# A change to a kernel

A Trainium2 kernel in raw Bass. Each change is traced through the code before it is run; then its result is given, and at the end why.

## The inputs

From the reference program:

~~~python
D_MODEL = 1024
BATCH = 1
SEQ = 1024
DEPTH = 2
GRID_W = 64
CTX_LEN = 256
HEAD_DIM = 64
GROUP_HEADS = 4
GROUP_WIDTH = GROUP_HEADS * HEAD_DIM
N_MIXERS = 4
MIX_WIDTH = N_MIXERS * GROUP_WIDTH
KV_HEADS = 2
KV_GROUPS = GROUP_HEADS // KV_HEADS
KV_WIDTH = KV_HEADS * HEAD_DIM
GDN_CONV = 3
GDN_CHUNK = 64
HGRN_CHUNK = 16
Q_BLOCK = 128
WINDOW = 128
ROPE_THETA = 10000.0
D_FF = 2816
FFN_CONV = 3
N_MOD = 6
EPS = 1e-6
NEG = -1e30
F32 = jnp.float32
IN_SIZES = (
    3 * GROUP_WIDTH,
    GROUP_WIDTH,
    2 * GROUP_HEADS,
    2 * GROUP_HEADS,
    GROUP_WIDTH,
    2 * KV_WIDTH,
    GROUP_WIDTH,
    2 * KV_WIDTH,
    GROUP_WIDTH,
    2 * GROUP_WIDTH,
    GROUP_WIDTH,
    GROUP_WIDTH,
)
IN_WIDTH = sum(IN_SIZES)
kernel_name = 'hybrid_parallel_heads_dit_block'
_drawn_inputs = setup_inputs
def setup_inputs(seed: int = 0) -> dict:
    key = jax.random.key(seed)
    ks = jax.random.split(key, 25)
    def normal(k, shape, scale):
        return jax.random.normal(k, shape, F32) * scale
    def gain(k, shape):
        return 1.0 + 0.05 * jax.random.normal(k, shape, F32)
    dt = jnp.exp(jax.random.uniform(ks[14], (DEPTH, 2, GROUP_HEADS), F32, math.log(1e-3), math.log(1e-1)))
    return {
        'x': normal(ks[0], (BATCH, SEQ, D_MODEL), 1.0),
        'c': normal(ks[1], (BATCH, D_MODEL), 1.0),
        'ctx': normal(ks[2], (BATCH, CTX_LEN, D_MODEL), 1.0),
        'c_ctx': normal(ks[3], (D_MODEL,), 1.0),
        'ada_w': normal(ks[4], (DEPTH, D_MODEL, N_MOD * D_MODEL), D_MODEL ** -0.5),
        'ada_b': normal(ks[5], (DEPTH, N_MOD * D_MODEL), 0.02),
        'norm_pre_mix': gain(ks[6], (DEPTH, D_MODEL)),
        'norm_post_mix': gain(ks[7], (DEPTH, D_MODEL)),
        'norm_pre_ffn': gain(ks[8], (DEPTH, D_MODEL)),
        'norm_post_ffn': gain(ks[9], (DEPTH, D_MODEL)),
        'w_in': normal(ks[10], (DEPTH, D_MODEL, IN_WIDTH), D_MODEL ** -0.5),
        'w_out': normal(ks[11], (DEPTH, MIX_WIDTH, D_MODEL), MIX_WIDTH ** -0.5),
        'gdn_conv_w': normal(ks[12], (DEPTH, GDN_CONV, 3 * GROUP_WIDTH), GDN_CONV ** -0.5),
        'gdn_a_log': jnp.log(jax.random.uniform(ks[13], (DEPTH, 2, GROUP_HEADS), F32, 1.0, 16.0)),
        'gdn_dt_bias': dt + jnp.log(-jnp.expm1(-dt)),
        'gdn_norm': gain(ks[15], (DEPTH, HEAD_DIM)),
        'attn_q_norm': gain(ks[16], (DEPTH, HEAD_DIM)),
        'attn_k_norm': gain(ks[17], (DEPTH, HEAD_DIM)),
        'swa_sink': normal(ks[18], (DEPTH, GROUP_HEADS), 0.5),
        'hgrn_lb_raw': normal(ks[19], (DEPTH, 2, GROUP_WIDTH), 0.5),
        'hgrn_norm': gain(ks[20], (DEPTH, HEAD_DIM)),
        'ffn_w_up': normal(ks[21], (DEPTH, D_MODEL, 2 * D_FF), D_MODEL ** -0.5),
        'ffn_conv_w': normal(ks[22], (DEPTH, FFN_CONV, 2 * D_FF), FFN_CONV ** -0.5),
        'ffn_conv_b': normal(ks[23], (DEPTH, 2 * D_FF), 0.02),
        'ffn_w_down': normal(ks[24], (DEPTH, D_FF, D_MODEL), D_FF ** -0.5),
    }
def setup_inputs(seed=0):
    import zlib
    import numpy as np
    out = dict(_drawn_inputs(seed))
    spreads = {}
    factors = {'gdn_norm': 2.953,
     'attn_q_norm': 8.0,
     'attn_k_norm': 8.0,
     'swa_sink': 59.076,
     'hgrn_lb_raw': 7.213,
     'hgrn_norm': 2.904,
     'ffn_conv_b': 4.096}
    for name, (base, spread) in spreads.items():
        noise = np.random.default_rng([zlib.crc32(name.encode()), seed]).standard_normal(out[name].shape)
        drawn = base * np.exp(spread * noise) if base else spread * noise
        out[name] = jnp.asarray(drawn.astype(out[name].dtype))
    for name, factor in factors.items():
        out[name] = (out[name] * factor).astype(out[name].dtype)
    return out
~~~

## The kernel

This version passes the check below. Parts that the changes do not touch are left out, as marked.

~~~python
from contextlib import ExitStack
import numpy as np
import concourse.bass as bass
from concourse import mybir
ALU = mybir.AluOpType
ACT = mybir.ActivationFunctionType
F32 = mybir.dt.float32
F32R = mybir.dt.float32r
U32 = mybir.dt.uint32
BF16 = mybir.dt.bfloat16
AX_X = mybir.AxisListType.X
P = 128
D_MODEL = 1024
SEQ = 1024
# ... lines 15 to 19 left out
KD = D_MODEL // P
NT = T // P
D_FF = 2816
KF = D_FF // P
FG = 2
N_FG = KF // FG
# ... lines 26 to 38 left out
V_GCONV = V_POST_FFN + KD
# ... lines 40 to 48 left out
V_SINK = V_LB + DEPTH * 4
# ... lines 50 to 63 left out
PAIRS = 6
# ... lines 65 to 104 left out
class Chip:
# ... lines 106 to 114 left out
    def sb(self, stack, name, shape, dt=F32, side=None):
        return stack.enter_context(self.nc.sbuf_tensor(f"{name}_{self.count}", shape, dt, side=side))
    def twin(self, stack, name, shape):
        whole = self.sb(stack, name, shape)
        offset = self.nc.sbuf_base - 4 * int(np.prod(shape[1:]))
        return whole, self.nc.alloc_sbuf_tensor_at(f"{name}_rest_{self.count}", shape, F32R, offset=offset)
    def banks(self, stack, name, n):
        return stack.enter_context(self.nc.psum_tensor(f"{name}_{self.count}", [P, n * 512], F32))
    def sem(self, stack, name):
        return stack.enter_context(self.nc.semaphore(f"{name}_{self.count}"))
# ... lines 125 to 144 left out
        self.sem, self.base = sem, 0
    def at(self, n):
        return self.base + n
# ... lines 148 to 219 left out
    act.activation(out, sums, ACT.Ln, scale=1.0 / width, bias=k.eps[:, 0:1]).then_inc(own, 1)
    act.wait_ge(own, 1)
    act.sem_inc(own, -1)
    act.activation(out, out, ACT.Exp, scale=-0.5).then_inc(own, 1)
# ... lines 224 to 226 left out
    def __init__(self, k, st, n, m_shift, m_scale, sq, acc, r, ps, spill=None, ada=None):
        self.k, self.n, self.m_shift, self.m_scale = k, n, m_shift, m_scale
        self.sq, self.acc, self.r, self.ps, self.spill, self.ada = sq, acc, r, ps, spill, ada
# ... lines 230 to 277 left out
        k, n, acc, r, own = self.k, self.n, self.acc, self.r, self.own_v
# ... lines 279 to 337 left out
        for lo, w in SEGS:
# ... lines 339 to 342 left out
def split_products(pe, ps, w, rhs, n_k, n, ready=None):
    for t in range(n_k):
        if ready is not None:
            pe.wait_ge(ready[t % 2], 1)
            pe.sem_inc(ready[t % 2], -1)
        for i, (a, b) in enumerate(((0, 0), (1, 0), (0, 1))):
            for lo, width in SEGS:
                if lo < n:
                    mm = pe.matmul(ps[:, lo:lo + width], w[a][:, t, :], rhs[b][:, t, lo:lo + width],
                                   start=(t == 0 and i == 0), stop=(t == n_k - 1 and i == 2))
    return mm
# ... lines 354 to 356 left out
        raw, w_lo = k.twin(st, "w_raw", [P, 2, KD, P])
        out = k.sb(st, "rows", [P, 2, T])
        sq, acc = k.sb(st, "sq", [P, 2, T]), k.sb(st, "acc", [P, T])
        ps = [k.banks(st, f"ps{s}", 3) for s in range(2)]
        w_in, w_free, hi_dve, w_pe = (k.sems(st, s, 2) for s in ("w_in", "w_free", "hi_dve", "w_pe"))
        ps_full, ps_free = k.sems(st, "ps_full", 2), k.sems(st, "ps_free", 2)
# ... lines 363 to 508 left out
def residual_phase(k, y, x, n, m_gate, reload=None):
    with k.phase() as st:
# ... lines 511 to 513 left out
        ps = k.banks(st, "ps", 3)
# ... lines 515 to 605 left out
def rows_phase(k, jobs, trig=None):
    with k.phase() as st:
        raw = k.sb(st, "raw", [P, 2, T])
# ... lines 609 to 611 left out
        ps = [k.banks(st, f"ps{s}", 3) for s in range(2)]
# ... lines 613 to 626 left out
        def scalar_front(act, s, job):
            act.wait_ge(raw_in[s], 16)
            act.sem_inc(raw_in[s], -16)
            if job.taps is not None:
                act.activation(job.dest, raw[:, s, :], ACT.Copy,
                               scale=k.vec(V_GCONV + 6 + job.taps)).then_inc(own_a, 1)
# ... lines 633 to 652 left out
        def scalar_back(act, s, job):
            if job.width is not None:
# ... lines 655 to 658 left out
                act.activation(r[:, s, :], ps[s][:, 0:T], ACT.Sqrt, scale=1.0 / job.width,
                               bias=k.eps[:, 0:1]).then_inc(own_a, 1)
# ... lines 661 to 772 left out
def gate_phase(k, pairs, oT_tile, z_tile, gain_col, n):
    with k.phase() as st:
# ... lines 775 to 777 left out
        ps = [k.banks(st, f"ps{s}", 3) for s in range(2)]
# ... lines 779 to 888 left out
def gdn_rows_phase(k, qkv):
    with k.phase() as st:
        raw = k.sb(st, "raw", [P, 3, T])
        sq = k.sb(st, "sq", [P, 2, T])
        ps = [k.banks(st, f"ps{s}", 3) for s in range(2)]
# ... lines 894 to 971 left out
def gdn_mixer_phase(k, qkv, bg_rows, out, with_ctx):
    with k.phase() as st:
# ... lines 974 to 984 left out
        last = [bg_rows[:, 2 * P * d:2 * P * (d + 1)].rearrange("q (r a f) -> q r a f", r=2, a=2) for d in range(2)]
# ... lines 986 to 994 left out
        after = k.sb(st, "after", [P, 2, NT, H])
# ... lines 996 to 1071 left out
        with k.nc.Block() as block:
            @block.tensor
            def _(pe):
                def prologue():
# ... lines 1076 to 1079 left out
                    for n in range(batches):
# ... lines 1081 to 1091 left out
                        else:
                            src = 4 if n < 10 else 2
# ... lines 1094 to 1116 left out
                def sums(f):
# ... lines 1118 to 1377 left out
            def _(act):
# ... lines 1379 to 1441 left out
                def key_solve(i):
# ... lines 1443 to 1447 left out
                    act.activation(wtn[:, :, :, :].rearrange("q d a t -> q (d a t)"), DT[:, :], ACT.Copy,
                                   scale=-1.0).then_inc(w_copied.sem, 1)
# ... lines 1450 to 1727 left out
def hgrn_mixer_phase(k, o, with_ctx):
    with k.phase() as st:
# ... lines 1730 to 1732 left out
        raw = k.sb(st, "raw", [P, 2, T])
# ... lines 1734 to 1813 left out
        with k.nc.Block() as block:
# ... lines 1815 to 1828 left out
            def _(act):
# ... lines 1830 to 1846 left out
                def gather(a, l):
                    for g in both:
                        first = 10 * g
# ... lines 1850 to 1860 left out
                def widest(a):
                    for g, (c0, w) in enumerate(groups):
                        wait_products(act, a, PAIRS - 1, g)
                        wait_read(act, "lv", a, PAIRS - 2, g)
                        src = place_of("lv", a, PAIRS - 1, g)[:, :].rearrange("q (p y) -> q p y", p=2)[:, :, 0:w * HD]\
                            .rearrange("q p (c m) -> q p c m", m=HD)
                        for r in both:
                            for x in both:
                                keys = slice(HD * r + 32 * x, HD * r + 32 * x + 32)
                                cols = slice(32 * (1 - x), 32 * (1 - x) + 32)
# ... lines 1871 to 1896 left out
            def _(dve):
# ... lines 1898 to 1922 left out
                def scale_queries(a, l, g):
                    first, last = 10 * g, min(10 * g + 10, 2 * blocks)
# ... lines 1925 to 1963 left out
                def output(a):
                    for g, (c0, w) in enumerate(groups):
                        dve.wait_ge(out_done.sem, out_done.at(2 * a + g + 1))
                        place = o[:, a, c0 * P:(c0 + w) * P].rearrange("q (c r m) -> q r c m", r=2, m=HD)
                        src = place_of("out", a, g)[:, :].rearrange("q (r y) -> q r y", r=2)[:, :, 0:w * HD]\
# ... lines 1969 to 2010 left out
            def _(pool):
                def scale(a, l, g):
                    first, last = 10 * g, 10 * g + 10
# ... lines 2014 to 2160 left out
def attention_rows_phase(k, tiles, normed, table, QA, QB, KA, KB, VO):
    with k.phase() as st:
        rot = k.sb(st, "rot", [P, 2, SEQ])
        ps = [k.banks(st, f"ps{s}", 3) for s in range(2)]
        ps_rot = k.banks(st, "ps_rot", 2)
        raw = [k.oT[:, i, :] for i in (0, 1, 4, 5)]
# ... lines 2167 to 2180 left out
        with k.nc.Block() as block:
# ... lines 2182 to 2229 left out
            def _(dve):
# ... lines 2231 to 2244 left out
                for g in range(2):
                    dve.tensor_tensor(KA[far_rows[g], g, :], raw[0][own_rows[g], :],
                                      KA[own_rows[g], g, :].bitcast(F32), ALU.subtract).then_inc(lo_dve.sem, 1)
                rope(2)
                for x in range(2):
                    dve.wait_ge(hi_done.sem, hi_done.at(3 + 2 * x))
                    dve.tensor_tensor(QB[own_rows[0], x, :], raw[1 + x][own_rows[0], :],
                                      QA[own_rows[0], x, :].bitcast(F32), ALU.subtract).then_inc(lo_dve.sem, 1)
                dve.wait_ge(lo_dve.sem, lo_dve.at(4))
            @block.gpsimd
            def _(pool):
# ... lines 2256 to 2267 left out
                for j in range(3):
                    pool.wait_ge(rot_done.sem, rot_done.at(j + 1))
                    pool.tensor_tensor(raw[j][:, 0:SEQ], raw[j][:, 0:SEQ], cos, ALU.mult).then_inc(cos_done.sem, 1)
                pool.wait_ge(cos_done.sem, cos_done.at(3))
                for x in range(2):
                    pool.wait_ge(hi_done.sem, hi_done.at(4 + 2 * x))
                    pool.tensor_tensor(QB[own_rows[1], 2 + x, :], raw[1 + x][own_rows[1], :],
                                       QA[own_rows[1], 2 + x, :].bitcast(F32), ALU.subtract).then_inc(lo_pool.sem, 1)
                pool.wait_ge(lo_pool.sem, lo_pool.at(2))
            @block.tensor
            def _(pe):
                def sums(j):
# ... lines 2280 to 2320 left out
        self.g, self.heads, self.first, self.width = g, heads, first, width
# ... lines 2322 to 2354 left out
def attention_phase(k, QA, QB, KA, KB, VO, oT_tile, window, table, with_ctx):
    with k.phase() as st:
# ... lines 2357 to 2372 left out
        scale = HD ** -0.5
# ... lines 2374 to 2391 left out
        with k.nc.Block() as block:
            @block.tensor
            def _(pe):
# ... lines 2395 to 2420 left out
                def products(n, i):
# ... lines 2422 to 2426 left out
                    for key, h, q, w, at, out, bands in blocks[n].units[i]:
                        cols = slice(key * P, (key + 1) * P)
# ... lines 2429 to 2467 left out
            def _(act):
# ... lines 2469 to 2476 left out
                def rows(n):
# ... lines 2478 to 2483 left out
                    if window:
                        if n >= 3:
                            act.wait_ge(den_done.sem, den_done.at(n - 2))
                        for e, h in enumerate(b.heads):
                            at = slice(e * b.width, (e + 1) * b.width)
                            ins = act.activation(sinks[HD:P, n % 3, at], mrow[o:o + HD, at], ACT.Exp,
                                                 scale=scale, bias=k.vecs[o:o + HD, V_SINK + h:V_SINK + h + 1])
# ... lines 2491 to 2508 left out
            def _(dve):
# ... lines 2510 to 2526 left out
                def rows(n):
# ... lines 2528 to 2533 left out
                    dve.tensor_tensor(place, mrow[o + 32:o + HD, 0:512].rearrange("p (a f) -> p a f", f=b.width),
                                      place.bitcast(F32), ALU.subtract).then_inc(mlo_done.sem, 1)
                def output(n):
                    b = blocks[n]
                    dve.wait_ge(pv_done.sem, pv_done.at(first_unit[n + 1]))
                    if window:
                        dve.wait_ge(sink_done.sem, sink_done.at(n + 1))
                        dve.tensor_tensor(share[:, n % 2, :], outs[n % 2][HD:P, 0:512], sinks[HD:P, n % 3, :],
                                          ALU.add).then_inc(den_done.sem, 1)
# ... lines 2543 to 2598 left out
class Refresh:
    def __init__(self, k, segs, orders, m_gate, m_shift, m_scale, y, sq1, sq2, acc1, acc2, r1, r2, sums):
        self.k, self.segs, self.orders = k, segs, orders
        self.m_gate, self.m_shift, self.m_scale = m_gate, m_shift, m_scale
        self.y, self.sq1, self.sq2, self.acc1, self.acc2, self.r1, self.r2, self.sums = (
            y, sq1, sq2, acc1, acc2, r1, r2, sums)
# ... lines 2605 to 2610 left out
    def mod(self, m, s, t):
        c = 1 if self.segs[s][0] >= SEQ else 0
        return self.k.mods[:, m * KD + t, c:c + 1]
    def cols(self, s):
        lo, w = self.segs[s]
        return slice(lo, lo + w)
    def square1(self, act, s, p, src):
# ... lines 2618 to 2627 left out
        act.activation(into, src, ACT.Square).then_inc(sq1_done.sem, 1)
    def add1(self, dve, s, p):
# ... lines 2630 to 2632 left out
        if p:
# ... lines 2634 to 2636 left out
            dve.tensor_tensor(acc, acc, self.sq1[:, p % 2, 0:w], ALU.add).then_inc(acc1_done.sem, 1)
# ... lines 2638 to 2653 left out
    def exp1(self, act, s):
# ... lines 2655 to 2657 left out
        act.activation(self.r1[:, 0:w], self.r1[:, 0:w], ACT.Exp, scale=-0.5).then_inc(r1_done.sem, 1)
# ... lines 2659 to 2665 left out
    def add_x(self, dve, s, p):
# ... lines 2667 to 2670 left out
        dve.tensor_tensor(x, x, self.y(s, t), ALU.add).then_inc(x_added.sem, 1)
    def square2(self, act, s, p):
        w, t = self.segs[s][1], self.orders[s][p]
# ... lines 2674 to 2683 left out
        act.activation(into, self.k.xT[:, t, self.cols(s)], ACT.Square).then_inc(sq2_done.sem, 1)
    def add2(self, dve, s, p):
        w = self.segs[s][1]
        sq2_done, acc2_done = self.mark("sq2_done"), self.mark("acc2_done")
        dve.wait_ge(sq2_done.sem, sq2_done.at(8 * s + p + 1))
        if p:
            if p > 1:
                dve.wait_ge(acc2_done.sem, acc2_done.at(7 * s + p - 1))
            dve.tensor_tensor(self.acc2[:, 0:w], self.acc2[:, 0:w], self.sq2[:, p % 2, 0:w], ALU.add)\
                .then_inc(acc2_done.sem, 1)
    def sum2(self, pe, s):
        w = self.segs[s][1]
        acc2_done, sum2_done, ln2_done = self.mark("acc2_done"), self.mark("sum2_done"), self.mark("ln2_done")
        pe.wait_ge(acc2_done.sem, acc2_done.at(7 * s + 7))
        if s:
            pe.wait_ge(ln2_done.sem, ln2_done.at(s))
        pe.matmul(self.sums[1][:, 0:w], self.k.const(C_ONES), self.acc2[:, 0:w], start=True, stop=True)\
            .then_inc(sum2_done.sem, 1)
    def ln2(self, act, s):
        w = self.segs[s][1]
        sum2_done, ln2_done, h_done = (self.mark(m) for m in "sum2_done ln2_done h_done".split())
        act.wait_ge(sum2_done.sem, sum2_done.at(s + 1))
        if s:
            act.wait_ge(h_done.sem, h_done.at(8 * s))
        act.activation(self.r2[:, 0:w], self.sums[1][:, 0:w], ACT.Ln, scale=1.0 / D_MODEL, bias=self.k.eps[:, 0:1])\
            .then_inc(ln2_done.sem, 1)
    def exp2(self, act, s):
        w = self.segs[s][1]
        ln2_done, r2_done = self.mark("ln2_done"), self.mark("r2_done")
        act.wait_ge(ln2_done.sem, ln2_done.at(s + 1))
        act.activation(self.r2[:, 0:w], self.r2[:, 0:w], ACT.Exp, scale=-0.5).then_inc(r2_done.sem, 1)
    def factors(self, act, s):
        if s >= 1:
            self.ln1(act, s - 1)
        if s >= 2:
            self.ln2(act, s - 2)
        if s >= 1:
            self.exp1(act, s - 1)
        if s >= 2:
            self.exp2(act, s - 2)
    def scale_x(self, dve, s, t):
        w = self.segs[s][1]
        r2_done, h_done = self.mark("r2_done"), self.mark("h_done")
        dve.wait_ge(r2_done.sem, r2_done.at(s + 1))
        dve.scalar_tensor_tensor(self.k.h[:, t, self.cols(s)], self.k.xT[:, t, self.cols(s)],
                                 self.mod(self.m_scale, s, t), self.r2[:, 0:w], ALU.mult, ALU.mult)\
            .then_inc(h_done.sem, 1)
    def upper(self, act, s, t):
        h_done, hi_done = self.mark("h_done"), self.mark("hi_done")
        act.wait_ge(h_done.sem, h_done.at(8 * s + t + 1))
        act.activation(self.k.hi[:, t, self.cols(s)], self.k.h[:, t, self.cols(s)], ACT.Identity,
                       bias=self.mod(self.m_shift, s, t)).then_inc(hi_done.sem, 1)
    def lower(self, dve, s, t):
        hi_done, lo_done = self.mark("hi_done"), self.mark("lo_done")
        dve.wait_ge(hi_done.sem, hi_done.at(8 * s + t + 1))
        dve.scalar_tensor_tensor(self.k.lo[:, t, self.cols(s)], self.k.h[:, t, self.cols(s)],
                                 self.mod(self.m_shift, s, t), self.k.hi[:, t, self.cols(s)].bitcast(F32),
                                 ALU.add, ALU.subtract).then_inc(lo_done.sem, 1)
    def close(self):
        n = len(self.segs)
        for name in self.names:
            per = {"acc1_done": 7, "acc2_done": 7, "sum1_done": 1, "ln1_done": 1, "r1_done": 1, "sum2_done": 1,
                   "ln2_done": 1, "r2_done": 1}.get(name, 8)
            self.k.mark(name).base += per * n
def segment_products(pe, place, w, rhs, cols, n_k, wait=None):
    for t in range(n_k):
        if wait is not None:
            wait(t)
        for i, (a, b) in enumerate(((0, 0), (1, 0), (0, 1))):
            mm = pe.matmul(place, w[a][:, t, :], rhs[b][:, t, cols],
                           start=(t == 0 and i == 0), stop=(t == n_k - 1 and i == 2))
    return mm
def mix_out_ffn_phase(k, a, layer, n):
    with k.phase() as st:
        f = k.xT
        segs = [(0, 512)] + [(lo, 256) for lo in range(512, n, 256)]
        last = len(segs) - 1
        tiles = range(KD)
        orders = [list(tiles) if s % 2 == 0 else list(reversed(tiles)) for s in range(last + 1)]
        wu_hi = k.sb(st, "wu_hi", [P, 2, KD, P], F32R)
        wu_raw, wu_lo = k.twin(st, "wu_raw", [P, 2, KD, P])
        wd_hi = k.sb(st, "wd_hi", [P, FG, D_MODEL], F32R)
        wd_raw, wd_lo = k.twin(st, "wd_raw", [P, FG, D_MODEL])
        g_hi, at_g = k.sb(st, "g_hi", [P, 2, FG, T], F32R), k.nc.sbuf_base
        at_g -= 4 * 2 * FG * T
        g_whole, g_lo = k.twin(st, "g_whole", [P, 2, FG, T])
# ... lines 2770 to 2776 stand in the diff
        w_more, more_raw = over("w_more", [P, KD, P], at_g + 24576, F32R), over("more_raw", [P, KD, P], at_g + 28672)
        more_lo = over("more_lo", [P, KD, P], at_g + 28672, F32R)
        sq1, sq2 = over("sq1", [P, 2, 512], at_g + 32768), over("sq2", [P, 2, 512], at_g + 36864)
        acc1, acc2 = over("acc1", [P, 2, 512], at_y), over("acc2", [P, 512], at_y + 4096)
        r1, r2 = over("r1", [P, 512], at_y + 6144), over("r2", [P, 512], at_y + 8192)
        by_tile = "p (t m) -> p t m"
        w_raw, w_hi, w_lo = ([u[:, 1]] + [d[:, q, :].rearrange(by_tile, m=P) for q in range(2)] + [m[:, :, :]]
                             for u, d, m in ((wu_raw, wd_raw, more_raw), (wu_hi, wd_hi, w_more), (wu_lo, wd_lo, more_lo)))
        if last % 2:
            w_raw, w_hi, w_lo = w_raw[::-1], w_hi[::-1], w_lo[::-1]
        instances = [(s, p, orders[s][p]) for s in range(last + 1) for p in tiles]
# ... lines 2788 to 2799 left out
        ref = Refresh(k, segs, orders, 2, 3, 4, lambda s, t: mixed[s % 2][:, t, 0:segs[s][1]],
                      sq1, sq2, acc1, acc2, r1, r2, sums)
        sq1_done, x_added, lo_done = k.mark("sq1_done"), k.mark("x_added"), k.mark("lo_done")
        wu_in, wu_free, wu_pool, wu_pe = (k.sems(st, s, 2) for s in ("wu_in", "wu_free", "wu_pool", "wu_pe"))
        wd_in, wd_free, wd_pool, wd_pe = (k.sems(st, s, 2) for s in ("wd_in", "wd_free", "wd_pool", "wd_pe"))
        up_act, down_dve, ps_free, centre_dve, y_free = (
            k.sems(st, s, 2) for s in ("up_act", "down_dve", "ps_free", "centre_dve", "y_free"))
# ... lines 2807 to 2813 stand in the diff
            return ps[i % 2][:, at:at + w]
        def cols(s):
            lo, w = segs[s]
            return slice(lo, lo + w)
        def nth_in(j):
            return len([m for m in range(j + 1) if loads[m][0] % 4 == loads[j][0] % 4])
        def load_up(sp, j, u, s):
            sp.wait_ge(wu_free[s], 1)
            sp.sem_inc(wu_free[s], -1)
            sp.dma_start(wu_raw[:, s], a["w_up"][layer, s * KF + j * FG + u]).then_inc(wu_in[s], 16)
        def load_down(sp, j):
            for u in range(FG):
# ... lines 2826 to 2831 stand in the diff
            for s in range(2):
                load_up(sp, j, 1, s)
            if not last:
                for s in range(2):
                    load_up(sp, j + 1, 0, s)
        def tensor_first_up(pe):
            pe.wait_ge(evicted.sem, evicted.at(end))
            for g, (lo, w) in enumerate(segs):
                if g == last - 1:
                    ref.sum2(pe, last)
                for s in range(2):
                    if g == 0:
                        pe.wait_ge(wu_pe[s], 1)
                        pe.sem_inc(wu_pe[s], -1)
                        pe.wait_ge(ps_free[s], 1)
                        pe.sem_inc(ps_free[s], -1)
                    mm = segment_products(pe, ps[s][:, lo:lo + w], (wu_hi[:, s], wu_lo[:, s]), (k.hi, k.lo), cols(g), KD,
                                          lambda t: pe.wait_ge(lo_done.sem, lo_done.at(8 * g + t + 1)))
                    if g == len(segs) - 1:
# ... lines 2851 to 2853 left out
        def tensor_tile(pe, s):
            pe.wait_ge(wu_pe[s], 1)
            pe.sem_inc(wu_pe[s], -1)
            pe.wait_ge(ps_free[s], 1)
            pe.sem_inc(ps_free[s], -1)
            split_products(pe, ps[s], (wu_hi[:, s], wu_lo[:, s]), (k.hi, k.lo), KD, n).then_inc(up_act[s], 1)
        def tensor_up(pe):
# ... lines 2861 to 2867 stand in the diff
            pe.wait_ge(g_pe, FG)
# ... lines 2869 to 2878 stand in the diff
            act.activation(wu_hi[:, s], wu_raw[:, s], ACT.Copy).then_inc(own["act"], 1)
# ... lines 2880 to 2890 stand in the diff
        def centre(act, j, u, s):
            act.wait_ge(up_act[s], 1)
            act.sem_inc(up_act[s], -1)
            act.sem_inc(wu_free[s], 1)
            act.wait_ge(y_free[s], 1)
            act.sem_inc(y_free[s], -1)
            act.activation(k.taps[:, s, 0:4], k.vecs[:, bass.ds(V_FCONV + s * KF + j * FG + u, 4, 2 * KF)],
                           ACT.Copy).then_inc(own["act"], 1)
            act.wait_ge(own["act"], 1)
            act.sem_inc(own["act"], -1)
            act.activation(y[:, s, 0:n], ps[s][:, 0:n], ACT.Identity, scale=k.taps[:, s, 1:2],
                           bias=k.taps[:, s, 3:4]).then_inc(own["act"], 1)
# ... lines 2903 to 2905 left out
        def scalar_group(act, j, parity, first=False, last=False):
            for u in range(FG):
# ... lines 2908 to 2920 left out
                if u == 0 and not first:
                    round_down(act)
                act.wait_ge(whole_act, 1)
                act.sem_inc(whole_act, -1)
                act.activation(g_hi[:, parity, u, 0:n], g_whole[:, parity, u, 0:n], ACT.Copy).then_inc(own["act"], 1)
# ... lines 2926 to 2928 left out
        def vector_up(dve):
            for u in range(FG):
                for s in range(2):
                    dve.wait_ge(centre_dve[s], 1)
                    dve.sem_inc(centre_dve[s], -1)
                    for lo, hi in parts:
                        dve.scalar_tensor_tensor(y[:, s, lo + 1:hi], ps[s][:, lo:hi - 1],
                                                 k.taps[:, s, 0:1], y[:, s, lo + 1:hi],
                                                 ALU.mult, ALU.add).then_inc(own["dve"], 1)
                        dve.wait_ge(own["dve"], 1)
                        dve.sem_inc(own["dve"], -1)
                        dve.scalar_tensor_tensor(y[:, s, lo:hi - 1], ps[s][:, lo + 1:hi],
                                                 k.taps[:, s, 2:3], y[:, s, lo:hi - 1],
                                                 ALU.mult, ALU.add).then_inc(own["dve"], 1)
                        dve.wait_ge(own["dve"], 1)
# ... lines 2944 to 2963 stand in the diff
            pool.sem_inc(wu_pool[s], -1)
            pool.tensor_tensor(wu_lo[:, s], wu_raw[:, s], wu_hi[:, s].bitcast(F32), ALU.subtract)\
                .then_inc(own["pool"], 1)
# ... lines 2967 to 2977 stand in the diff
                pool.sem_inc(wd_pe[u], 1)
        def pool_group(pool, parity, first=False, last=False):
            for u in range(FG):
# ... lines 2981 to 2987 left out
                pool.tensor_tensor(g_whole[:, parity, u, 0:n], y[:, 0, 0:n], y[:, 1, 0:n], ALU.mult)\
# ... lines 2989 to 2994 left out
                if u == 0 and not first:
                    rest_down(pool)
                pool.wait_ge(hi_pool, 1)
                pool.sem_inc(hi_pool, -1)
                pool.tensor_tensor(g_lo[:, parity, u, 0:n], g_whole[:, parity, u, 0:n],
                                   g_hi[:, parity, u, 0:n].bitcast(F32), ALU.subtract).then_inc(own["pool"], 1)
# ... lines 3001 to 3003 left out
        with k.nc.Block() as block:
            @block.sync
            def _(sp):
                def spill(s):
                    sp.wait_ge(x_added.sem, x_added.at(8 * s + 8))
                    sp.dma_start(k.x_dram[:, :, cols(s)], k.xT[:, :, cols(s)]).then_inc(spilled.sem, 16)
                for j, (t, before) in enumerate(loads):
# ... lines 3011 to 3014 left out
                    sp.dma_start(w_raw[t % 4], a["w_out"][layer, t]).then_inc(w_in[t % 4].sem, 16)
                    if j == 5:
                        sp.dma_start(wu_raw[:, 0], a["w_up"][layer, 0]).then_inc(wu_in[0], 16)
                sp.wait_ge(out_done.sem, out_done.at(end - 3))
                sp.dma_start(wu_raw[:, 1], a["w_up"][layer, KF]).then_inc(wu_in[1], 16)
# ... lines 3020 to 3022 left out
                sync_group(sp, 0, first=True)
                with sp.Fori(0, N_FG // 2 - 1) as i:
                    for b in range(2):
# ... lines 3026 to 3032 stand in the diff
                    pe.wait_ge(w_lo_done.sem, w_lo_done.at(load_of[i] + 1))
                    if i >= 4:
                        pe.wait_ge(sq1_done.sem, sq1_done.at(i - 3))
                    def halves(u):
                        pe.wait_ge(o_lo_done.sem, o_lo_done.at(8 * s + u + 1))
                    segment_products(pe, place_of(i), (w_hi[t % 4], w_lo[t % 4]), (k.hi, k.o_lo), cols(s), KD,
                                     halves if p == 0 else None).then_inc(out_done.sem, 1)
                    if s >= 2 and p == 0:
                        ref.sum2(pe, s - 2)
                    if s and p == 0:
                        ref.sum1(pe, s - 1)
                ref.sum2(pe, last - 1)
                ref.sum1(pe, last)
                tensor_first_up(pe)
                with pe.Fori(0, N_FG // 2) as i:
# ... lines 3048 to 3054 stand in the diff
                    act.activation(k.hi[:, t, cols(s)], k.oT[:, t, cols(s)], ACT.Copy).then_inc(o_hi_done.sem, 1)
                def evict(i):
                    s, p, t = instances[i]
# ... lines 3058 to 3060 left out
                    act.activation(mixed[s % 2][:, t, 0:segs[s][1]], place_of(i), ACT.Copy).then_inc(evicted.sem, 1)
                    ref.square1(act, s, p, place_of(i))
                for t in tiles:
# ... lines 3064 to 3073 stand in the diff
                                ref.upper(act, s - 2, u)
                    if s < last:
                        round_o(s + 1, p)
# ... lines 3077 to 3085 stand in the diff
                with act.Fori(0, N_FG // 2 - 1) as i:
                    for b in range(2):
# ... lines 3088 to 3097 stand in the diff
                    dve.wait_ge(o_hi_done.sem, o_hi_done.at(8 * s + t + 1))
                    dve.tensor_tensor(k.o_lo[:, t, cols(s)], k.oT[:, t, cols(s)], k.hi[:, t, cols(s)].bitcast(F32),
                                      ALU.subtract).then_inc(o_lo_done.sem, 1)
                def rest_w(j):
                    q = loads[j][0] % 4
                    dve.wait_ge(w_hi_done.sem, w_hi_done.at(j + 1))
                    dve.tensor_tensor(w_lo[q], w_raw[q], w_hi[q].bitcast(F32), ALU.subtract).then_inc(w_lo_done.sem, 1)
                for s in range(2):
                    dve.sem_inc(ps_free[s], 1)
                    dve.sem_inc(wd_free[s], 1)
                for t in tiles:
                    rest_o(0, t)
                    if t in (1, 3, 5):
                        rest_w(t // 2)
                for i, (s, p, t) in enumerate(instances):
# ... lines 3113 to 3123 stand in the diff
                            for u in group:
                                ref.add_x(dve, s - 1, u)
# ... lines 3126 to 3136 stand in the diff
                dve.wait_ge(evicted.sem, evicted.at(end))
                dve.wait_ge(out_done.sem, out_done.at(end))
# ... lines 3139 to 3156 stand in the diff
                vector_down(dve, first=True)
                vector_up(dve)
                vector_down(dve)
                with dve.Fori(0, N_FG // 2 - 1) as i:
# ... lines 3161 to 3167 stand in the diff
                    dve.wait_ge(wd_free[s], 1)
                    dve.sem_inc(wd_free[s], -1)
            @block.gpsimd
            def _(pool):
                for s in range(2):
                    pool.sem_inc(y_free[s], 1)
                def weights(j):
# ... lines 3175 to 3177 left out
                def first_up(s):
                    pool.wait_ge(wu_in[s], 16)
                    pool.sem_inc(wu_in[s], -16)
                    pool.tensor_copy(wu_hi[:, s], wu_raw[:, s]).then_inc(own["pool"], 1)
                    pool.wait_ge(own["pool"], 1)
                    pool.sem_inc(own["pool"], -1)
                    pool.tensor_tensor(wu_lo[:, s], wu_raw[:, s], wu_hi[:, s].bitcast(F32), ALU.subtract)\
# ... lines 3185 to 3188 left out
                for j in range(len(loads)):
                    weights(j)
                    if j == 7:
                        first_up(0)
                first_up(1)
                pool_group(pool, 0, first=True)
                with pool.Fori(0, N_FG // 2 - 1) as i:
                    for b in range(2):
# ... lines 3197 to 3203 stand in the diff
        ref.close()
        for q in range(4):
            w_in[q].base += 16 * len([t for t, _ in loads if t % 4 == q])
        for m, count in ((w_hi_done, len(loads)), (w_lo_done, len(loads)), (o_hi_done, end), (o_lo_done, end),
                         (out_done, end), (evicted, end), (spilled, 16 * (last + 1))):
            m.base += count
def store_phase(k, a):
    with k.phase() as st:
        done = k.sem(st, "done")
        with k.nc.Block() as block:
            @block.sync
            def _(sp):
                sp.dma_start(a["out"], k.xT[:, :, 0:SEQ]).then_inc(done, 16)
                sp.wait_ge(done, 16)
                sp.sem_inc(done, -16)
def build(nc, a):
    k = Chip(nc)
    with ExitStack() as st:
        k.whole = st
# ... lines 3223 to 3228 left out
        k.eps = k.sb(st, "eps", [P, 1])
# ... lines 3230 to 3236 left out
        for layer in range(DEPTH):
# ... lines 3238 to 3261 left out
def layouts(x, c, ctx, c_ctx, ada_w, ada_b, norm_pre_mix, norm_post_mix, norm_pre_ffn, norm_post_ffn,
            w_in, w_out, gdn_conv_w, gdn_a_log, gdn_dt_bias, gdn_norm, attn_q_norm, attn_k_norm,
            swa_sink, hgrn_lb_raw, hgrn_norm, ffn_w_up, ffn_conv_w, ffn_conv_b, ffn_w_down):
    def cols(v):
        return np.asarray(v).reshape(-1, P).T
    def tiles(w, n_k):
# ... lines 3268 to 3279 left out
    w_in, vecs, ins = np.asarray(w_in), [], []
# ... lines 3281 to 3283 left out
        for at in (0, 512):
            q = rest[:, at:at + 256].reshape(-1, H, HD)[:, heads]
            rest[:, at:at + 256] = q.reshape(-1, 256)
        last = np.zeros((D_MODEL, P), w.dtype)
# ... lines 3288 to 3323 left out
~~~

## The check

Each version is built for the chip and then run in the instruction-level simulator with its race detector on. The run must end, and the outputs must be finite and agree with the reference within bounds. A version can fail by a data race, a semaphore race, a deadlock, NaN or inf, wrong values, a read of memory that it has not written, or a refusal by the build. The simulator fills memory that was never written with NaN and refuses most reads of bytes that still belong to an earlier tile.

## Change 1, to the kernel above

~~~diff
--- before.py
+++ after.py
@@ -2770,7 +2770,8 @@
         y = k.sb(st, "y", [P, 2, T])
         at_y = k.nc.sbuf_base - 4 * 2 * T
         ps = [k.banks(st, f"ps{s}", 3) for s in range(2)]
-        sums = [k.banks(st, f"sum{s}", 1) for s in range(2)]
+        spare = k.banks(st, "spare", 2)
+        sums = [spare[:, 0:512], spare[:, 512:1024]]
         def over(name, shape, offset, dt=F32):
             return k.nc.alloc_sbuf_tensor_at(f"{name}_{k.count}", shape, dt, offset=offset)
         mixed = [over("mixed_even", [P, KD, 512], at_g), over("mixed_odd", [P, KD, 256], at_g + 16384)]
@@ -2807,7 +2808,10 @@
         taps_act, gate_pool, value_pool, whole_act, hi_pool, g_pe = (
             k.sem(st, s) for s in ("taps_act", "gate_pool", "value_pool", "whole_act", "hi_pool", "g_pe"))
         own = {e: k.sem(st, f"own_{e}") for e in ("act", "dve", "pool")}
+        spare_dve, spare_free = k.sem(st, "spare_dve"), k.sem(st, "spare_free")
         parts = conv_parts(n)
+        whole = "p s t m -> p s (t m)"
+        last_raw, last_hi, last_lo = (x[:, :, :, :].rearrange(whole) for x in (wu_raw, wu_hi, wu_lo))
         def place_of(i):
             w = segs[instances[i][0]][1]
             at = 512 * (i % 4 // 2)
@@ -2826,6 +2830,11 @@
                 sp.wait_ge(wd_free[u], 1)
                 sp.sem_inc(wd_free[u], -1)
                 sp.dma_start(wd_raw[:, u], a["w_down"][layer, j * FG + u]).then_inc(wd_in[u], 16)
+        def load_last_down(sp):
+            for u in range(FG):
+                sp.wait_ge(wu_free[u], 1)
+                sp.sem_inc(wu_free[u], -1)
+                sp.dma_start(last_raw[:, u], a["w_down"][layer, (N_FG - 1) * FG + u]).then_inc(wd_in[u], 16)
         def sync_group(sp, j, first=False, last=False):
             if not first:
                 load_down(sp, j - 1)
@@ -2861,7 +2870,7 @@
             for u in range(FG):
                 for s in range(2):
                     tensor_tile(pe, s)
-        def tensor_down(pe, parity):
+        def tensor_down(pe, parity, w=(wd_hi, wd_lo)):
             for u in range(FG):
                 pe.wait_ge(wd_pe[u], 1)
                 pe.sem_inc(wd_pe[u], -1)
@@ -2869,10 +2878,21 @@
             pe.sem_inc(g_pe, -FG)
             for o in range(KD):
                 s, cols = o % 2, slice(o * P, (o + 1) * P)
-                pe.wait_ge(ps_free[s], 1)
-                pe.sem_inc(ps_free[s], -1)
-                split_products(pe, ps[s], (wd_hi[:, :, cols], wd_lo[:, :, cols]), (g_hi[:, parity], g_lo[:, parity]),
-                               FG, n).then_inc(down_dve[s], 1)
+                weights, g = [x[:, :, cols] for x in w], (g_hi[:, parity], g_lo[:, parity])
+                if o == 1:
+                    pe.wait_ge(spare_free, 1)
+                    pe.sem_inc(spare_free, -1)
+                    for at in range(0, SEQ, 512):
+                        mm = segment_products(pe, spare[:, at:at + 512], weights, g, slice(at, at + 512), FG)
+                    if n > SEQ:
+                        pe.wait_ge(ps_free[1], 1)
+                        pe.sem_inc(ps_free[1], -1)
+                        mm = segment_products(pe, ps[1][:, SEQ:n], weights, g, slice(SEQ, n), FG)
+                    mm.then_inc(spare_dve, 1)
+                else:
+                    pe.wait_ge(ps_free[s], 1)
+                    pe.sem_inc(ps_free[s], -1)
+                    split_products(pe, ps[s], weights, g, FG, n).then_inc(down_dve[s], 1)
         def round_up(act, s):
             act.wait_ge(wu_in[s], 16)
             act.sem_inc(wu_in[s], -16)
@@ -2880,11 +2900,11 @@
             act.wait_ge(own["act"], 1)
             act.sem_inc(own["act"], -1)
             act.sem_inc(wu_pool[s], 1)
-        def round_down(act):
+        def round_down(act, hi=wd_hi, raw=wd_raw):
             for u in range(FG):
                 act.wait_ge(wd_in[u], 16)
                 act.sem_inc(wd_in[u], -16)
-                act.activation(wd_hi[:, u], wd_raw[:, u], ACT.Copy).then_inc(own["act"], 1)
+                act.activation(hi[:, u], raw[:, u], ACT.Copy).then_inc(own["act"], 1)
                 act.wait_ge(own["act"], 1)
                 act.sem_inc(own["act"], -1)
                 act.sem_inc(wd_pool[u], 1)
@@ -2944,20 +2964,32 @@
                         dve.sem_inc(own["dve"], -1)
                     dve.sem_inc(ps_free[s], 1)
                     dve.sem_inc(value_pool if s else taps_act, 1)
-        def vector_down(dve, first=False):
+        def vector_down(dve, first=False, last_group=False):
+            def add(o, src, lo, hi):
+                if first:
+                    ins = dve.tensor_copy(f[:, o, lo:hi], src)
+                else:
+                    ins = dve.tensor_tensor(f[:, o, lo:hi], src, f[:, o, lo:hi], ALU.add)
+                ins.then_inc(own["dve"], 1)
+                dve.wait_ge(own["dve"], 1)
+                dve.sem_inc(own["dve"], -1)
             for o in range(KD):
                 s = o % 2
+                if o == 1:
+                    dve.wait_ge(spare_dve, 1)
+                    dve.sem_inc(spare_dve, -1)
+                    add(o, spare[:, :], 0, SEQ)
+                    dve.sem_inc(spare_free, 1)
+                    if n > SEQ:
+                        add(o, ps[1][:, SEQ:n], SEQ, n)
+                        dve.sem_inc(ps_free[1], 1)
+                    continue
                 dve.wait_ge(down_dve[s], 1)
                 dve.sem_inc(down_dve[s], -1)
-                if o == KD - 1:
+                if o == KD - 1 and not last_group:
                     for u in range(FG):
                         dve.sem_inc(wd_free[u], 1)
-                if first:
-                    dve.tensor_copy(f[:, o, 0:n], ps[s][:, 0:n]).then_inc(own["dve"], 1)
-                else:
-                    dve.tensor_tensor(f[:, o, 0:n], ps[s][:, 0:n], f[:, o, 0:n], ALU.add).then_inc(own["dve"], 1)
-                dve.wait_ge(own["dve"], 1)
-                dve.sem_inc(own["dve"], -1)
+                add(o, ps[s][:, 0:n], 0, n)
                 dve.sem_inc(ps_free[s], 1)
         def rest_up(pool, s):
             pool.wait_ge(wu_pool[s], 1)
@@ -2967,11 +2999,11 @@
             pool.wait_ge(own["pool"], 1)
             pool.sem_inc(own["pool"], -1)
             pool.sem_inc(wu_pe[s], 1)
-        def rest_down(pool):
+        def rest_down(pool, hi=wd_hi, raw=wd_raw, lo=wd_lo):
             for u in range(FG):
                 pool.wait_ge(wd_pool[u], 1)
                 pool.sem_inc(wd_pool[u], -1)
-                pool.tensor_tensor(wd_lo[:, u], wd_raw[:, u], wd_hi[:, u].bitcast(F32), ALU.subtract)\
+                pool.tensor_tensor(lo[:, u], raw[:, u], hi[:, u].bitcast(F32), ALU.subtract)\
                     .then_inc(own["pool"], 1)
                 pool.wait_ge(own["pool"], 1)
                 pool.sem_inc(own["pool"], -1)
@@ -3026,7 +3058,7 @@
                         sync_group(sp, i * 2 + (1 + b))
                 sync_group(sp, N_FG - 2)
                 sync_group(sp, N_FG - 1, last=True)
-                load_down(sp, N_FG - 1)
+                load_last_down(sp)
             @block.tensor
             def _(pe):
                 for i, (s, p, t) in enumerate(instances):
@@ -3048,7 +3080,7 @@
                     for b in range(2):
                         tensor_up(pe)
                         tensor_down(pe, b)
-                tensor_down(pe, 0)
+                tensor_down(pe, 0, (last_hi, last_lo))
             @block.scalar
             def _(act):
                 def round_o(s, t):
@@ -3064,10 +3096,10 @@
                     round_o(0, t)
                 for i, (s, p, t) in enumerate(instances):
                     evict(i)
-                    if p == 0:
+                    if p == 1:
                         ref.factors(act, s)
-                    if 1 <= p <= 4:
-                        for u in (2 * p - 2, 2 * p - 1):
+                    if 2 <= p <= 5:
+                        for u in (2 * p - 4, 2 * p - 3):
                             if s >= 1:
                                 ref.square2(act, s - 1, u)
                             if s >= 2:
@@ -3077,9 +3109,11 @@
                 ref.factors(act, last + 1)
                 for u in tiles:
                     ref.square2(act, last, u)
-                    ref.upper(act, last - 1, u)
+                ref.upper(act, last - 1, 0)
                 ref.ln2(act, last)
                 ref.exp2(act, last)
+                for u in tiles[1:]:
+                    ref.upper(act, last - 1, u)
                 for u in tiles:
                     ref.upper(act, last, u)
                 scalar_group(act, 0, 0, first=True)
@@ -3088,10 +3122,7 @@
                         scalar_group(act, i * 2 + (1 + b), 1 - b)
                 scalar_group(act, N_FG - 2, 1)
                 scalar_group(act, N_FG - 1, 0, last=True)
-                round_down(act)
-                for s in range(2):
-                    act.wait_ge(wu_free[s], 1)
-                    act.sem_inc(wu_free[s], -1)
+                round_down(act, last_hi, last_raw)
             @block.vector
             def _(dve):
                 def rest_o(s, t):
@@ -3113,11 +3144,11 @@
                     ref.add1(dve, s, p)
                     if i + 3 in fresh:
                         rest_w(fresh[i + 3])
-                    if s and p == 1:
+                    if s and p == 2:
                         dve.wait_ge(evicted.sem, evicted.at(8 * s))
                         dve.wait_ge(out_done.sem, out_done.at(8 * s))
-                    if 1 <= p <= 4:
-                        group = (2 * p - 2, 2 * p - 1)
+                    if 2 <= p <= 5:
+                        group = (2 * p - 4, 2 * p - 3)
                         if s >= 1:
                             for u in group:
                                 ref.scale_y(dve, s - 1, u)
@@ -3126,11 +3157,11 @@
                         if s >= 2:
                             for u in group:
                                 ref.scale_x(dve, s - 2, u)
-                    if s >= 1 and 1 <= p <= 5:
-                        for u in range(max(2 * p - 3, 0), min(2 * p - 1, KD)):
+                    if s >= 1 and 2 <= p <= 6:
+                        for u in range(max(2 * p - 5, 0), min(2 * p - 3, KD)):
                             ref.add2(dve, s - 1, u)
-                    if s >= 2 and 1 <= p <= 5:
-                        for u in range(max(2 * p - 3, 0), min(2 * p - 1, KD)):
+                    if s >= 2 and 2 <= p <= 6:
+                        for u in range(max(2 * p - 5, 0), min(2 * p - 3, KD)):
                             ref.lower(dve, s - 2, u)
                     if s < last:
                         rest_o(s + 1, p)
@@ -3139,18 +3170,23 @@
                 for u in range(KD + 2):
                     if u < KD:
                         ref.scale_y(dve, last, u)
-                        ref.scale_x(dve, last - 1, u)
                     if 1 <= u <= KD:
                         ref.add_x(dve, last, u - 1)
-                        ref.lower(dve, last - 1, u - 1)
                     if u >= 2:
                         ref.add2(dve, last, u - 2)
+                for u in tiles:
+                    ref.scale_x(dve, last - 1, u)
+                    if u > 1:
+                        ref.lower(dve, last - 1, u - 2)
+                for u in range(KD - 2, KD):
+                    ref.lower(dve, last - 1, u)
                 for u in tiles:
                     ref.scale_x(dve, last, u)
                     if u > 1:
                         ref.lower(dve, last, u - 2)
                 for u in range(KD - 2, KD):
                     ref.lower(dve, last, u)
+                dve.sem_inc(spare_free, 1)
                 vector_up(dve)
                 vector_up(dve)
                 dve.wait_ge(spilled.sem, spilled.at(16 * (last + 1)))
@@ -3161,7 +3197,9 @@
                     for b in range(2):
                         vector_up(dve)
                         vector_down(dve)
-                vector_down(dve)
+                vector_down(dve, last_group=True)
+                dve.wait_ge(spare_free, 1)
+                dve.sem_inc(spare_free, -1)
                 for s in range(2):
                     dve.wait_ge(ps_free[s], 1)
                     dve.sem_inc(ps_free[s], -1)
@@ -3197,7 +3235,7 @@
                         pool_group(pool, 1 - b)
                 pool_group(pool, 1)
                 pool_group(pool, 0, last=True)
-                rest_down(pool)
+                rest_down(pool, last_hi, last_raw, last_lo)
                 for s in range(2):
                     pool.wait_ge(y_free[s], 1)
                     pool.sem_inc(y_free[s], -1)
~~~

### Trace

1. The diff, hunk by hunk.
 - PSUM: `sums` becomes two one-bank halves of `spare` (2 banks).
 - New semaphores `spare_dve`, `spare_free`; new views `last_raw/last_hi/last_lo` of `wu_raw/wu_hi/wu_lo`.
 - `load_last_down`: the last w_down group goes into `wu_raw`, waiting on `wu_free[u]`, counted on `wd_in[u]`.
 - `tensor_down`: tile o=1 goes to `spare`, plus `ps[1][:, SEQ:n]` if n > SEQ; weights become a parameter.
 - `round_down`, `rest_down`: buffers become parameters.
 - `vector_down`: helper `add`, spare path for o=1, no `wd_free` increment in the last group.
 - Sync, tensor and scalar tails use the last views; ACT drops its `wu_free` waits.
 - ACT refresh: factors at p=1, squares and uppers at p=2..5. DVE shifts likewise, add2/lower at p=2..6.
 - ACT refresh tail: `upper(last - 1, 0)`, then `ln2(last)`, `exp2(last)`, then `upper(last - 1, 1..7)`.
 - DVE refresh tail: scale_x/lower of last-1 move to a loop of their own after scale_y/add_x/add2 of last; then `spare_free` +1.
 - DVE end drains `spare_free`; Pool's last `rest_down` uses the last views.

2. PSUM space: `ps` takes 2 x 3 = 6 banks and `spare` 2, total 8, as with the two former sums. `spare[:, 0:512]` and `spare[:, 512:1024]` are each one full 2 KiB bank, so no start flag clears the other half's bits. Closed.

3. Are `spare_free` and `spare_dve` balanced? DVE seeds 1 after `scale_x(last, u)`, which waited `r2_done.at(last + 1)`. ACT sets that only after waiting `ln2_done`, so the last read of `sums[1]` is finished; `sums[0]` was read by ln1(last), earlier still. PE takes 1 per group, DVE returns 1 after its `own["dve"]` wait, and the final wait takes the leftover. With n = 1280 the last matmul of `ps[1][:, SEQ:n]` carries `spare_dve`; the Trainium skill (TensorE: Matmul & The Clock Gate) says matmuls complete in program order, so the spare banks are complete too. With n = 1024, o=1 neither takes nor returns `ps_free[1]` on either side. Closed.

4. Can the last w_down load overwrite live data? `wu_free[s]` rises in `centre`, after `up_act[s]`, which follows the matmuls reading `wu_hi` and `wu_lo`. The u=0 increment of group 10 is taken by `load_up(sp, j, 1, s)`, so the `load_last_down` wait needs the u=1 increment. ACT has by then passed `round_down` for group 9 (at u=0), so `wd_in[u]` is back at 0. `last_raw[:, u]` is [P, 1024], fully loaded before `round_down(act, last_hi, last_raw)` reads it. Closed.

5. `wd_free`: seed 1, ten `load_down` calls (groups 0..9), ten non-last `vector_down` calls (1 + 1 + 4 x 2), leftover 1 for the final drain. Closed. `wd_pe[u]` can receive group 10's increment before PE has taken group 9's, but Pool raises both in order and group 10's data is in other buffers, so PE's first wait still sees group 9 ready. No wrong read follows.

6. Steady refresh, s=2. ACT: evict(16), evict(17), then ln1(1), ln2(0), exp1(1), exp2(0). PE issued sum2(0) and sum1(1) at p=0, before the p=1 product, so both sums arrive. At p=2 DVE does scale_y(1, 0..1), add_x(1, 0..1), scale_x(0, 0..1), then add2(1, 0), waiting on square2(1, 0), and lower(0, 0), waiting on upper(0, 0). ACT at p=2 does square2(0), upper(0), square2(1), upper(1), all fed by earlier DVE issues. add2 ranges: p=2 gives 0; p=3 gives 1, 2; p=4 gives 3, 4; p=5 gives 5, 6; p=6 gives 7: eight tiles. No cycle here. The position of `spill` among the loads is left out, so its effect on x_added moving to p=5 stays open.

7. Refresh tail, with n = 1280: segs are (0,512), (512,256), (768,256), (1024,256), so last = 3. ACT's new order: squares of 3, upper(2, 0), ln2(3), exp2(3), upper(2, 1..7). Does `ln2(last)` need anything from segment 2's scale_x? The function says `if s: act.wait_ge(h_done.sem, h_done.at(8 * s))`; for s=3 that is `h_done` >= 24. Only `scale_x` raises `h_done`, so all eight scale_x of segment 2 must have finished.

8. DVE's new loop, with `h_done` at 16 from segments 0 and 1:
 - u=0: scale_x(2,0), h_done 17.
 - u=1: scale_x(2,1), 18.
 - u=2: scale_x(2,2), 19; lower(2,0) waits `hi_done.at(8 * s + t + 1)` = 17. ACT's upper(2,0) supplies it, since h_done 17 is enough for it.
 - u=3: scale_x(2,3), 20; lower(2,1) waits `hi_done` >= 18.
 The eighteenth `hi_done` is upper(2,1), which ACT issues after ln2(3). ACT stands at ln2(3) waiting for `h_done` >= 24, while DVE can reach only 20 before its wait at lower(2,1).

9. Could another increment open the cycle? `hi_done` rises only in `upper`, on ACT; `h_done` only in `scale_x`, on DVE. Each engine's stream is in order and a blocked wait holds what follows. The squares of 3 and sum2(3) do not help: ln2 needs both waits. For n = 1024, last = 2: ACT waits `h_done` >= 16, DVE stops at 12 waiting `hi_done` >= 10, with ACT's count at 9. The same cycle.

10. Was the cycle there before? The former ACT loop issued `ref.upper(act, last - 1, u)` for all u before `ref.ln2(act, last)`, so DVE's lowers were fed and all eight scale_x finished. The reordering creates it. Were DVE to issue all eight scale_x before any lower, it would not arise, but the printed loop has `if u > 1: ref.lower(dve, last - 1, u - 2)` inside.

11. Weighing: the spare bank path, the reuse of the up-weight buffers and the semaphore totals hold. The tail cycle between ACT's ln2(last) and DVE's lower(last-1, 1) depends on no timing and is reached in the first layer, before any w_down work. The forecast is that the run stops there in a deadlock.

Verdict before the run: it deadlocks (chance of passing: 3 in 100).

### Result

The version deadlocked.

~~~text
DeadlockException: Deadlock detected!
simulate(): machine quiescent with 64 timeline(s) still parked — deadlock:
  core 0 I-12697: parked on SemWait { wait: SyncWait { sync_type: semaphore, id: 250, ant_name: Some("wu_free0_19"), wait_mode: sem_ge_imm, wait_value: Some(1), wait_reg: None }, receive_overhead_ns: 0 }
  core 0 I-13887: parked on SemWait { wait: SyncWait { sync_type: semaphore, id: 174, ant_name: Some("mark25_5"), wait_mode: sem_ge_imm, wait_value: Some(66), wait_reg: None }, receive_overhead_ns: 29 }
~~~

## Trying a fix

Steps 7 to 9 found this cycle. In the message, wait_value 66 on mark25_5 fits at(18) with a likely base of 48, for hi_done or the dependent lo_done; wu_free0_19 is a follower. All eight scale_x must precede the lowers; a DVE repair keeps ACT's order.

~~~diff
--- before.py
+++ after.py
@@ -3177,7 +3177,5 @@
                 for u in tiles:
                     ref.scale_x(dve, last - 1, u)
-                    if u > 1:
-                        ref.lower(dve, last - 1, u - 2)
-                for u in range(KD - 2, KD):
+                for u in tiles:
                     ref.lower(dve, last - 1, u)
                 for u in tiles:
~~~

All eight scale_x(last - 1) now need only r2_done from the earlier exp2, so h_done reaches 8 * last and ln2(last) runs. PE issues sum2(last) before it needs lo_done of last - 1. ACT then feeds the lowers in order, and the counts stay the same. The remaining risk is a second fault in the spare bank or last w_down path, which the first run never reached; their printed counts close. Chance of passing: 88 in 100.

The patched version passed the check.

The pass confirms that freeing `h_done` from the lowers removes the deadlock; the patched version was not run on a chip. It cures the fault and gives up the interleaving of `scale_x(last - 1, u)` with the lowers. "All eight scale_x must precede the lowers" is too strong: `lower(last - 1, 0)` could stay, since `upper(last - 1, 0)` precedes `ln2(last)`. ACT's tail was another place to mend.

## Why change 1 failed

A wait that guards a shared buffer demands every read of its old contents: `ln2(s)` overwrites `r2` from column 0, so it waits for `h_done.at(8 * s)`. Before the change, all uppers of segment last-1 stood ahead of it.

A chip would hang too (not run): the code's waits are circular, and the Trainium skill (PSUM — Partial Sum Buffer) calls ScalarE and VectorE queues strict FIFO.

The trace in hindsight. The forecast was right. Steps 7 to 9 decided it; recounted, their numbers hold, for last = 3 and for last = 2. The pass of the patched version settles, for the simulator, the spare banks, the reused up-weight buffers and the spill order left open in step 6. Step 4 leans partly on left-out lines of `scalar_group`. Step 11's "first layer" is confirmed by the message through the suffix of `wu_free0_19`, the phase count of the first layer's `mix_out_ffn_phase`; the mark bases are not printed.

To carry over. When a change reorders one engine's instructions around a wait, count what the other engine can produce before its own first wait on the moved instructions, and compare it with the full count demanded.
